# A change to a kernel

A Trainium2 kernel in raw Bass. Each change is traced through the code before it is run; then its result is given, and at the end why.

## The inputs

From the reference program:

~~~python
D_MODEL = 1024
BATCH = 1
SEQ = 256
DEPTH = 2
DEC_BATCH = 8
DEC_SEQ = 4
PAST_LEN = 2048
PAGE_SIZE = 128
N_EVEN = (DEPTH + 1) // 2
N_ODD = DEPTH // 2
CHUNK = 128
EPS = 1e-6
A_HEADS = 4
A_DK = 128
A_DV = 256
A_WIDTH = A_HEADS * A_DV
B_HEADS = 16
B_HEADDIM = 64
B_WIDTH = B_HEADS * B_HEADDIM
B_GROUPS = 2
B_STATE = 128
B_CONV = 4
B_CONV_DIM = B_WIDTH + 2 * B_GROUPS * B_STATE
C_HEADS = 8
C_DK = 128
C_DV = 256
C_WIDTH = C_HEADS * C_DV
ROPE_BASE = 10000.0
D_FF = 2816
FFN_CONV = 3
A_IN = 2 * A_HEADS * A_DK + A_WIDTH + 2 * A_HEADS + A_WIDTH
B_IN = B_WIDTH + B_CONV_DIM + B_HEADS
EVEN_IN = A_IN + B_IN
EVEN_MIX = A_WIDTH + B_WIDTH
ODD_IN = 2 * C_HEADS * C_DK + 2 * C_WIDTH
kernel_name = 'mlstm_ssd_retention_convffn_hybrid_step'
~~~

The reference program's inputs, by name, type and shape:

~~~text
x_prompt: float32 [1, 256, 1024]
x_sample: float32 [8, 4, 1024]
state_mlstm_C: float32 [1, 8, 4, 128, 256]
state_mlstm_n: float32 [1, 8, 4, 128]
state_mlstm_m: float32 [1, 8, 4]
state_ssd_conv: float32 [1, 8, 3, 1536]
state_ssd_h: float32 [1, 8, 16, 64, 128]
state_ret_S: float32 [1, 8, 8, 128, 256]
state_ffn_conv: float32 [2, 8, 2, 5632]
norm_mix_g: float32 [2, 1024]
norm_ffn_g: float32 [2, 1024]
norm_final_g: float32 [1024]
even_w_in: float32 [1, 1024, 5656]
mlstm_igate_b: float32 [1, 4]
mlstm_fgate_b: float32 [1, 4]
mlstm_norm_g: float32 [1, 1024]
ssd_conv_w: float32 [1, 4, 1536]
ssd_conv_b: float32 [1, 1536]
ssd_dt_bias: float32 [1, 16]
ssd_A_log: float32 [1, 16]
ssd_D: float32 [1, 16]
ssd_norm_g: float32 [1, 1024]
even_w_out: float32 [1, 2048, 1024]
odd_w_in: float32 [1, 1024, 6144]
ret_norm_g: float32 [1, 2048]
odd_w_out: float32 [1, 2048, 1024]
ffn_w_up: float32 [2, 1024, 5632]
ffn_conv_w: float32 [2, 3, 5632]
ffn_conv_b: float32 [2, 5632]
ffn_w_down: float32 [2, 2816, 1024]
~~~

## The kernel

This version passes the check below. Parts that the changes do not touch are left out, as marked.

~~~python
import math
from contextlib import ExitStack
import numpy as np
import concourse.bass as bass
from concourse import mybir
F32 = mybir.dt.float32
F32R = mybir.dt.float32r
ALU = mybir.AluOpType
ACT = mybir.ActivationFunctionType
P = 128
D = 1024
KD = D // P
TP, NB, TS = 256, 8, 4
NS = NB * TS
T = TP + NS
EPS = 1e-6
AH, AV = 4, 256
CH, CV = 8, 256
BH, BP, BG = 16, 64, 2
HG = BH // BG
# ... lines 21 to 28 left out
PAIRS, SI0 = BH // 2, 3
LATE = ((0, 1, 2), (3, 4, 5), (6, 7))
TOGETHER = {"a": 1, "r": 2}
# ... lines 32 to 35 left out
BLK = 2 * P + P + NS
# ... lines 37 to 44 left out
PHASES = [("even", EVEN, KD), ("even_out", OUT, 16), ("up0", UP, KD), ("down0", OUT, KF),
          ("odd", ODD, KD), ("odd_out", OUT, 16), ("up1", UP, KD), ("down1", OUT, KF)]
def plan_tiles():
    tiles, start, at = [], {}, 0
# ... lines 49 to 66 left out
def parts():
# ... lines 68 to 79 left out
def _jobs():
# ... lines 81 to 85 left out
    def heads(kind, n, tail=()):
# ... lines 87 to 92 left out
        for h in range(n):
            if kind == "a" and 2 < h + 2 < n:
                job(f"abc{h + 2}", "act")
# ... lines 96 to 118 left out
    for i in range(PAIRS):
        for h in (2 * i + 2, 2 * i + 3):
            if h < BH:
                job(f"sbc{h}", "act")
# ... lines 123 to 150 left out
BEFORE, BANK, BORROWED = {}, {}, {"even": {}, "odd": {}}
def _banks():
    turns = {"mix": [], "even": [], "odd": []}
    for name, _ in JOBS:
        ring = "mix"
        if name.startswith(("xn", "sy", "ass", "ayt")):
            ring = "even"
# ... lines 158 to 166 left out
CONSTS = {}
_at = 0
for _name, _w in (("ident", P), ("ones", P), ("drop", BLK), ("dist", BLK), ("own", NB * NS), ("mine", NB),
                  ("cos", T), ("sin", T), ("retk", 3 * CH), ("retq", CH), ("fold", NS)):
    CONSTS[_name] = (_at, _w)
# ... lines 172 to 183 left out
for _t, _k0, _k1 in parts():
# ... lines 185 to 189 left out
            CHUNK_READ[_c] = ("tile", _t + 1) if _last else ("mid", _mid)
E_OUT, R_IN, R_OUT = (place(START[_p], 0)[0] for _p in ("even_out", "odd", "odd_out"))
def build(nc, xin, wts, consts, starts, vecs, sconv, fconv, c_in, r_in, h_in,
          y_out, c_out, cp_out, m_out, sconv_out, h_out, hp_out, r_out, rp_out, f_out):
    ctx = ExitStack()
    with ctx:
        words = nc.sbuf_bytes_remaining // 4 - 32
        at0 = nc.sbuf_base
        ctx.enter_context(nc.sbuf_tensor("arena", [P, words], F32))
        top = at0 + 4 * words
        class Area:
            def __init__(self, at):
                self.at = (at + 31) // 32 * 32
            def take(self, name, shape, dt=F32):
                t = nc.alloc_sbuf_tensor_at(name, shape, dt, offset=self.at)
                self.at += (int(np.prod(shape[1:])) * 4 + 31) // 32 * 32
                assert self.at <= top, name
                return t
        keep = Area(at0)
        xT = keep.take("xT", [P, KD, T])
        hH = keep.take("hH", [P, KD, T], F32R)
        hL = keep.take("hL", [P, KD, T], F32R)
        hF = keep.take("hF", [P, KD, T])
# ... lines 213 to 218 stand in the diff
        fst = keep.take("fst", [P, 2, 2 * KF, NB, W2])
        at_fout = keep.at
        fout = keep.take("fout", [P, 2 * KF, (NB + 1) * W2])
        sout = keep.take("sout", [P, XB, (NB + 1) * W1])
        xt = nc.alloc_sbuf_tensor_at("xt", [P, D], F32, offset=at_fout)
        rstd = keep.take("rstd", [P, T])
        conv = Area(keep.at)
        pad = conv.take("pad", [P, 4, 320])
        cy = conv.take("cy", [P, 4, 312])
        ffn = Area(conv.at)
        sgate = ffn.take("sgate", [P, 2, 312])
        hidF = ffn.take("hidF", [P, 3, T])
        HH = ffn.take("HH", [P, KF, T], F32R)
        HL = ffn.take("HL", [P, KF, T], F32R)
        att = Area(conv.at)
        E = att.take("E", [P, 2, BLK])
        Sp = att.take("Sp", [P, 2, BLK])
        qTm = att.take("qTm", [P, 2, NB, NS])
        kg = att.take("kg", [P, 2, 2, P])
        kgm = att.take("kgm", [P, NB, P], F32R)
        at_num = att.at
        num = att.take("num", [P, 2, 3, AV + 1])
        at_pout = att.at
        pout = att.take("pout", [P, 2, AV + 1])
        vT = nc.alloc_sbuf_tensor_at("vT", [P, 2, T], F32, offset=att.at)
        yF = att.take("yF", [P, 2, T])
        kgs = att.take("kgs", [P, P])
        kst = att.take("kst", [P, P], F32R)
        vst = att.take("vst", [P, AV + 2], F32R)
        stats = att.take("stats", [P, 3, 6])
        mv = att.take("mv", [P, 3, 2])
        sm = att.take("sm", [P, 8, 3])
        st = [att.take(f"st{i}", [P, 4, AV + 1]) for i in range(3)]
        early = Area(keep.at)
        st_a = st + [early.take(f"st{i}", [P, 4, AV + 1]) for i in (3, 4)]
        assert early.at <= conv.at
        ml = Area(att.at)
        qT = ml.take("qT", [P, AH, T])
        kT = ml.take("kT", [P, AH, T])
        vA = ml.take("vA", [P, 3, AH, AV + 1])
        y2 = Area(att.at)
        YH = y2.take("YH", [P, 8, T], F32R)
        YL = y2.take("YL", [P, 8, T], F32R)
        up = Area(y2.at)
        assert ffn.at <= up.at
        upH = up.take("upH", [P, KD, T], F32R)
        upL = up.take("upL", [P, KD, T], F32R)
        even = Area(max(ml.at, y2.at))
        xbcT = even.take("xbcT", [P, XB, T])
        zT = even.take("zT", [P, 8, T])
# ... lines 269 to 282 stand in the diff
        sd = Area(keep.at)
        cm = sd.take("cm", [P, BG, NB, NS])
        bnat = sd.take("bnat", [P, 3, BG, P])
        itmp = sd.take("itmp", [P, GW])
        xws = sd.take("xws", [P, D], F32R)
        bst = sd.take("bst", [P, BG, P], F32R)
        sd.at = max(sd.at, conv.at)
        xdt = sd.take("xdt", [P, 3, D])
        assert sd.at <= at_num
        sd = Area(at_num)
        bm = sd.take("bm", [P, NB, BG, P], F32R)
        sts = [sd.take(f"sts{i}", [P, GW])[:] for i in range(SSLOTS - 4)]
        sts += [hF[:, 2 * i:2 * i + 2, :].rearrange("p a t -> p (a t)")[:, 0:GW] for i in range(4)]
        assert sd.at <= att.at
        sd = Area(at_num)
        rst2 = sd.take("rst2", [P, BG, T])
        sd = Area(att.at)
        pst = nc.alloc_sbuf_tensor_at("pst", [P, 2, GW], F32, offset=sd.at)
        E2 = sd.take("E2", [P, 4, BLK])
        cbm = sd.take("cbm", [P, BG, BLK])
        assert sd.at <= ml.at
        odd = Area(att.at)
        rqT = odd.take("rqT", [P, CH, T])
        rkT = odd.take("rkT", [P, CH, T])
        rvA = odd.take("rvA", [P, 3, CH, CV])
        st_r = st + [odd.take(f"st{i}r", [P, 4, AV + 1]) for i in (3, 4)]
        gT = nc.alloc_sbuf_tensor_at("gT", [P, 8, T], F32, offset=keep.at)
# ... lines 310 to 312 left out
        def const(name):
            at, w = CONSTS[name]
            return cst[:, at:at + w]
        def v(name, i=0, p=P):
            return vec[0:p, VECS[name][0] + i:VECS[name][0] + i + 1]
        ident, ones, dist = (const(n) for n in ("ident", "ones", "dist"))
        own = const("own").rearrange("p (b l) -> p b l", b=NB)
        mine, fold = const("mine"), const("fold")
# ... lines 321 to 326 left out
        def sem(name):
            return ctx.enter_context(nc.semaphore(name))
        resets_in, kgm_ready, cm_ready = sem("resets_in"), sem("kgm_ready"), sem("cm_ready")
        x_in = [sem(f"x_in{i}") for i in range(2)]
        const_in, table_in, vec_in = sem("const_in"), sem("table_in"), sem("vec_in")
        sst_in, fst_in = sem("sst_in"), sem("fst_in")
        raw_in = [sem(f"raw_in{i}") for i in range(RING)]
        st_in = [sem(f"st_in{i}") for i in range(SLOTS)]
        st_out = [sem(f"st_out{i}") for i in range(SLOTS)]
        sts_in = [sem(f"sts_in{i}") for i in range(SSLOTS)]
        sts_out = [sem(f"sts_out{i}") for i in range(SSLOTS)]
        pout_out = [sem(f"pout_out{i}") for i in range(2)]
        pst_out, fout_out, small_out, y_stored = (sem(n) for n in ("pst_out", "fout_out", "small_out", "y_stored"))
        act_step, dve_step, pool_step = sem("act_step"), sem("dve_step"), sem("pool_step")
        hi_ready, lo_ready, mid_read = sem("hi_ready"), sem("lo_ready"), sem("mid_read")
        gemm_done, mix_done = sem("gemm_done"), sem("mix_done")
        gemm_dve, ssq_ready, tap_done = sem("gemm_dve"), sem("ssq_ready"), sem("tap_done")
        mix_act, mix_dve = sem("mix_act"), sem("mix_dve")
        blank = sem("blank")
        x_ready, sq_ready, rstd_ready = sem("x_ready"), sem("sq_ready"), sem("rstd_ready")
        xhi_ready, xlo_ready = sem("xhi_ready"), sem("xlo_ready")
        zeroed, fill_done, tail_done, conv_done = (sem(n) for n in ("zeroed", "fill_done", "tail_done", "conv_done"))
        silu_done, hid_ready, hidhi_ready, hidlo_ready = (sem(n) for n in ("silu_done", "hid_ready", "hidhi_ready", "hidlo_ready"))
        row_dve, row_act, slab_ready = sem("row_dve"), sem("row_act"), sem("slab_ready")
        exp_ready, drop_ready, qm_ready = sem("exp_ready"), sem("drop_ready"), sem("qm_ready")
        var_ready, inv_ready, yn_ready = sem("var_ready"), sem("inv_ready"), sem("yn_ready")
        yhi_ready, ylo_ready = sem("yhi_ready"), sem("ylo_ready")
        xws_ready, e_ready, xw_ready = sem("xws_ready"), sem("e_ready"), sem("xw_ready")
        dec_ready, bm_ready = sem("dec_ready"), sem("bm_ready")
        zq_ready, sq2_ready, srs_ready, yg_ready = (sem(n) for n in ("zq_ready", "sq2_ready", "srs_ready", "yg_ready"))
        rope_ready, y_ready, si_ready = sem("rope_ready"), sem("y_ready"), sem("si_ready")
# ... lines 358 to 363 stand in the diff
        class Steps:
            def __init__(self, eng, own_sem):
                self.eng, self.own, self.count, self.last = eng, own_sem, {}, None
            def do(self, ins, s=None):
                s = self.own if s is None else s
                self.count[s.name] = self.count.get(s.name, 0) + 1
                ins.then_inc(s, 1)
                self.last = (s, self.count[s.name])
            def settle(self):
                self.eng.wait_ge(*self.last)
        def wait_tile(eng, t):
            eng.wait_ge(gemm_done, t + 1)
        def wait_tile_empty(eng, t):
            eng.wait_ge(gemm_dve, t + 1)
        def wait_job(eng, name):
            eng.wait_ge(mix_done, JOB[name] + 1)
        def wait_empty(eng, name):
            n = JOB[name]
            eng.wait_ge(mix_act if JOBS[n][1] == "act" else mix_dve, JOB_EMPTIED[n])
        def wait_read(eng, c):
            kind, n = CHUNK_READ[c]
            eng.wait_ge(gemm_done if kind == "tile" else mid_read, n)
        def smp(ap):
            return ap[:, TP:T].rearrange("p (b t) -> p b t", b=NB)
        def padded(ap, w, at=0):
            s = at + w + TP
            return ap[:, s:s + NB * (w + TS)].rearrange("p (b t) -> p b t", b=NB)
        def bc(ap, axis, n):
            a = ap.unsqueeze(axis)
            return a.broadcast_to([*a.shape[:axis], n, *a.shape[axis + 1:]])
# ... lines 394 to 396 left out
        T0 = START["even"]
# ... lines 398 to 411 left out
        def _(sp):
# ... lines 413 to 425 left out
            def heads(kind, count, first, w):
                for h in range(count):
# ... lines 428 to 430 left out
                    for x in range(2):
                        n = 2 * hg + x
                        wait_empty(sp, f"{kind}ss{h}.{4 * x + 3}")
                        dst, _ = state_dram(n, True)
                        sp.dma_start(dst, state(n)[:, :, 0:w]).then_inc(st_out[n % SLOTS], 16)
# ... lines 436 to 441 left out
            for i in range(2):
                half = slice(i * KD // 2, (i + 1) * KD // 2)
# ... lines 444 to 451 left out
            sp.dma_start(resets[0:BH], starts).then_inc(resets_in, 16)
# ... lines 453 to 495 left out
        def _(pe):
            mm = nc.tensor.matmul
            def tiles(ts, rhs, operand=None, k0=0, k1=None):
# ... lines 499 to 506 left out
                for k in range(k0, k1):
                    if operand is not None:
                        pe.wait_ge(operand[0], operand[1] + k + 1)
                    for t in ts:
# ... lines 511 to 517 left out
                        mm(out, h, xh, start=(k == 0), stop=False)
                        mm(out, h, xl, start=False, stop=False)
                        last = mm(out, lo, xh, start=False, stop=(k == K - 1))
# ... lines 521 to 537 left out
                turn_of[0] += 1
                if BEFORE[name] is not None:
                    wait_empty(pe, BEFORE[name])
                elif BANK[name][0] != "mix":
                    t = START[BANK[name][0] + "_out"] - 4
                    wait_tile_empty(pe, t + (BANK[name][1] - t) % 4)
                return mb(name)
            def norm(n):
                out = free_bank(f"norm{n}")[:, 0:T]
                pe.wait_ge(ssq_ready, n + 1)
                mm(out, ones, hF[:, 0, :], start=True, stop=True).then_inc(mix_done, 1)
            def operand_of(n):
                return lambda k: (H[n][0][:, k, :], H[n][1][:, k, :])
            def turn(name, src):
                out = free_bank(name)
                for g, (a, n) in enumerate(((0, P), (P, P), (TP, NS))):
                    last = nc.tensor.transpose(out[0:n, g * P:(g + 1) * P], src[:, a:a + n], ident)
                last.then_inc(mix_done, 1)
            def turn_back(name, src):
                out = free_bank(name)
                for g, (a, n) in enumerate(((0, P), (P, P), (TP, NS))):
                    last = nc.tensor.transpose(out[:, a:a + n], src(g)[0:n], ident[0:n, 0:n])
                last.then_inc(mix_done, 1)
            def scores(out, k, q):
# ... lines 562 to 575 stand in the diff
                    pe.wait_ge(rope_ready, CH + h + 1)
                out = free_bank(f"{kind}sc{h}")
                scores(out, k, q).then_inc(mix_done, 1)
                turn(f"{kind}kn{h}", k)
            def middle(kind, h, hg, va, w, ahead):
                s = Sp[:, hg % 2, :]
                out = free_bank(f"{kind}oi{h}")
                pe.wait_ge(qm_ready, hg + 1)
                for b in range(NB):
                    n = 2 * hg + b // 4
                    pe.wait_ge(st_in[n % SLOTS], 16 * (n // SLOTS + 1))
                    last = mm(out[QUAD[b % 4], 0:w], qTm[:, hg % 2, b, :], state(n)[:, b % 4, 0:w],
                              start=(b < 4), stop=(b >= 4))
                last.then_inc(mix_done, 1)
                wait_empty(pe, f"{kind}sc{h}")
                out = free_bank(f"{kind}o0{h}")
                mm(out[:, 0:w], s[:, 0:P], va(0), start=True, stop=True).then_inc(mix_done, 1)
                out = free_bank(f"{kind}o1{h}")
                mm(out[:, 0:w], s[:, P:TP], va(0), start=True, stop=False)
                mm(out[:, 0:w], s[:, TP:TP + P], va(1), start=False, stop=True).then_inc(mix_done, 1)
                out = free_bank(f"{kind}sp{h}")
                wait_empty(pe, f"{kind}kn{h}")
                mm(out[:, 0:w], kg[:, hg % 2, 0, :], va(0), start=True, stop=False)
                mm(out[:, 0:w], kg[:, hg % 2, 1, :], va(1), start=False, stop=True).then_inc(mix_done, 1)
# ... lines 600 to 602 left out
                mm(out[0:NS, 0:w], s[0:NS, TP + P:BLK], va(2)[0:NS], start=True, stop=False)
                wait_empty(pe, f"{kind}oi{h}")
                mm(out[0:NS, 0:w], fold, num[:, hg % 2, 2, 0:w], start=False, stop=True).then_inc(mix_done, 1)
                pe.wait_ge(kgm_ready, hg + 1)
                pe.wait_ge(vst_ready, hg + 1)
                even, m = w + w % 2, TOGETHER[kind]
                for b in range(m - 1, NB, m):
                    out = free_bank(f"{kind}ss{h}.{b}")
                    for i in range(m):
                        last = mm(out[:, i * even:(i + 1) * even], kgm[STACK, b - m + 1 + i, :], vst[STACK, 0:even],
                                  start=True, stop=True)
                    last.then_inc(mix_done, 1)
# ... lines 615 to 630 left out
                    tiles([t0 + i], operand_of(n))
                for i in range(KD):
                    tiles([START[f"down{l}"] + i], lambda k: (HH[:, k, :], HL[:, k, :]),
                          (hidlo_ready, KF * l) if i == 0 else None)
            def qk_a(h):
                return qT[:, h, :], kT[:, h, :]
            def gate_columns():
                pe.wait_ge(slab_ready, 1)
                for s in range(2):
                    turn(f"col{s}", slab[:, s, :])
                out = free_bank("adec")
                for h in range(AH):
                    last = mm(out[:, h * NB:(h + 1) * NB], ident[0:AH, h:h + 1].broadcast_to([AH, P]),
                              rsm[0:AH, 2, 0:NB], start=True, stop=True)
                last.then_inc(mix_done, 1)
                out = free_bank("sdec")
                mm(out[:, 0:NB * BH], ones[0:BH, :], dg[0:BH, :, :].rearrange("p b h -> p (b h)"),
                   start=True, stop=True).then_inc(mix_done, 1)
            pe.wait_ge(blank, 1)
            for _ in range(WARM):
                mm(bank[0][:, 0:T], rstd[:, 0:P], rstd[:], start=True, stop=True)
            tiles([T0, T0 + 1], operand_of(0), (xlo_ready, 0))
            for t in range(T0 + 2, START["even_out"]):
                if t == COLS:
# ... lines 655 to 660 stand in the diff
                    row_max(2)
                tiles([t], operand_of(0))
                if t == T0 + 2:
                    pe.wait_ge(const_in, 16)
                    norm(0)
                if 9 <= t <= 16:
                    wait_tile_empty(pe, t - 1)
                    turn(f"v{t - 9}", vT[:, (t - 9) % 2, :])
            heads("a", AH, 0, qk_a, lambda g, h: vA[:, g, h, :], AV + 1)
            pe.wait_ge(silu_done, XB)
            for g in range(BG):
                out = free_bank(f"cb{g}")
                scores(out, xbcT[:, 8 + g, :], xbcT[:, 10 + g, :]).then_inc(mix_done, 1)
# ... lines 674 to 680 stand in the diff
                turn(f"xn{i}", xbcT[:, i, :])
            back("a", AH - 1, AH - 1)
            def sy(i):
                out = free_bank(f"sy{i}")
                pe.wait_ge(e_ready, 2 * i + 2)
                pair = [(slice(e * BP, (e + 1) * BP), slice((2 * i + e) * BP, (2 * i + e + 1) * BP), E2[:, (2 * i + e) % 4, :])
                        for e in range(2)]
                for half, x, e in pair:
                    mm(out[half, 0:TP], xdt[:, 0, x], e[:, 0:TP], start=True, stop=False)
                for half, x, e in pair:
                    mm(out[half, P:TP], xdt[:, 1, x], e[:, TP:TP + P], start=False, stop=False)
                for half, x, e in pair:
                    last = mm(out[half, TP:T], xdt[0:NS, 2, x], e[0:NS, TP + P:BLK], start=False, stop=True)
                last.then_inc(mix_done, 1)
            def si(g):
                out = free_bank(f"si{g}")
                pe.wait_ge(cm_ready, 1)
                for b in range(NB):
                    n = g * NB + b
                    pe.wait_ge(sts_in[n % SSLOTS], 16 * (n // SSLOTS + 1))
                    last = mm(out[QUAD[b % 4], :], cm[:, g, b, :], sts[n % SSLOTS], start=(b < 4), stop=(b >= 4))
                last.then_inc(mix_done, 1)
            def sx(g):
                out = free_bank(f"sx{g}")
                pe.wait_ge(si_ready, g + 1)
                for i in range(4):
                    last = mm(out[:, i * NS:(i + 1) * NS], itmp[:, i * P:(i + 1) * P], fold, start=True, stop=True)
                last.then_inc(mix_done, 1)
            def sp_(g):
                sl = slice(g * GW, (g + 1) * GW)
                out = free_bank(f"sp{g}")
                mm(out[:, :], bnat[:, 0, g, :], xdt[:, 0, sl], start=True, stop=False)
                mm(out[:, :], bnat[:, 1, g, :], xdt[:, 1, sl], start=False, stop=True).then_inc(mix_done, 1)
            def su(g, b):
                sl = slice(g * GW, (g + 1) * GW)
                out = free_bank(f"su{g}.{b}")
                mm(out[:, :], bm[STACK, b, g, :], xws[STACK, sl], start=True, stop=True).then_inc(mix_done, 1)
            for i in range(PAIRS):
                for h in (2 * i + 2, 2 * i + 3):
                    if h < BH:
                        sbc(h)
# ... lines 722 to 746 left out
            for g in range(BG):
                out = free_bank(f"sn{g}")
                for i in range(4):
                    pe.wait_ge(sq2_ready, 4 * g + i + 1)
                    last = mm(out[:, 0:T], ones, xbcT[:, 4 * g + i, :], start=(i == 0), stop=(i == 3))
                last.then_inc(mix_done, 1)
# ... lines 753 to 777 left out
        def _(eng):
# ... lines 779 to 781 left out
            def split(upto):
                while at[0] <= min(upto, CHUNKS - 1):
# ... lines 784 to 787 left out
                    s.do(act(wh[:, c % RING, :], raw[:, c % RING, :], ACT.Copy), hi_ready)
                    at[0] += 1
            def rsqrt(dst, src, n, ready):
                s.do(act(dst, src, ACT.Ln, scale=1.0 / n, bias=eps[0:dst.shape[0]]))
                s.settle()
                s.do(act(dst, dst, ACT.Exp, scale=-0.5), ready)
# ... lines 794 to 796 left out
            def high_and_square(n, i):
                if n < 4:
                    s.do(act(H[n][0][:, i, :], xT[:, i, :], ACT.Copy, scale=v(f"norm{n}", i)), xhi_ready)
# ... lines 800 to 812 left out
            def norm(n):
# ... lines 814 to 816 left out
                s.do(act(rstd[:], mb(f"norm{n}")[:, 0:T], ACT.Ln, scale=1.0 / D, bias=eps), mix_act)
                s.settle()
                s.do(act(rstd[:], rstd[:], ACT.Exp, scale=-0.5), rstd_ready)
            def first_tap(n, t, x, width, tap, bias):
                wait_tile_empty(eng, t)
                eng.wait_ge(fill_done, n + 1)
                s.do(act(cy[:, n % 4, 0:width], x[:, 0:width], ACT.Identity, scale=tap, bias=bias), tap_done)
            def y_high(n, dst, src):
                s.do(act(dst, src, ACT.Copy), yhi_ready)
            def weights(kind, h, hg):
# ... lines 827 to 829 left out
                if kind == "a":
                    wait_job(eng, f"abc{h}")
                    b = mb(f"abc{h}")
                    s.do(act(E[:, sl, 0:TP], b[:, 0:TP], ACT.Exp, bias=cols[:, 0, h:h + 1]))
                    s.do(act(E[:, sl, TP:TP + P], b[:, TP:TP + P], ACT.Exp, bias=cols[:, 1, h:h + 1]))
                    s.do(act(E[0:NS, sl, TP + P:BLK], b[0:NS, TP + P:BLK], ACT.Exp, bias=cols[0:NS, 2, h:h + 1]), mix_act)
                else:
                    s.do(act(E[:, sl, :], dist, ACT.Exp, scale=LOG_GAMMA[h]), exp_ready)
# ... lines 838 to 842 left out
            def keys(kind, h, hg):
                wait_job(eng, f"{kind}kn{h}")
                b = mb(f"{kind}kn{h}")
                def wk(g, n):
                    if kind == "a":
                        return cols[0:n, g, 96 + h:97 + h]
                    return const("retk")[0:n, g * CH + h:g * CH + h + 1]
                for g in range(2):
                    s.do(act(kg[:, hg % 2, g, :], b[:, g * P:(g + 1) * P], ACT.Copy, scale=wk(g, P)))
                if hg:
                    eng.wait_ge(kgm_ready, hg)
                for dst in (kst[ROW[0]], kst[ROW[2]], kgs[0:NS]):
                    s.do(act(dst, b[0:NS, TP:TP + P], ACT.Copy, scale=wk(2, NS)), mix_act if dst.dtype == F32 else kst_hi)
            def inverse(hg):
# ... lines 857 to 859 left out
                s.do(act(sm[:, 6, :], sm[:, 5, :], ACT.Exp, scale=-0.5), inv_ready)
            def heads(kind, count, first, Y, w, values):
# ... lines 862 to 864 left out
                if kind == "a":
                    s.do(act(vst[STACK, AV + 1:AV + 2], ones[STACK, 0:1], ACT.Copy, scale=0.0))
                for h in range(count):
# ... lines 868 to 871 left out
                    wq = cols[:, 2, 32 + h:33 + h] if kind == "a" else const("retq")[:, h:h + 1]
                    s.do(act(num[:, hg % 2, 2, 0:w], mb(f"{kind}oi{h}")[:, 0:w], ACT.Copy, scale=wq), mix_act)
                    for g in range(2):
                        wait_job(eng, f"{kind}o{g}{h}")
                        s.do(act(num[:, hg % 2, g, 0:w], mb(f"{kind}o{g}{h}")[:, 0:w], ACT.Copy), mix_act)
# ... lines 877 to 881 left out
                    s.do(act(pout[:, hg % 2, 0:w], mb(f"{kind}sp{h}")[:, 0:w], ACT.Copy), mix_act)
                    if h:
                        wait_job(eng, f"{kind}ss{h - 1}.{NB - 1}")
                    for row in ROW[0:2]:
                        s.do(act(vst[row, 0:w], values(h), ACT.Copy), vst_hi)
# ... lines 887 to 899 left out
            def ffn(l):
                t0 = START[f"up{l}"]
                split(last_chunk(t0 + 1) + 3)
                norm(2 * l + 1)
                def silu(j):
                    eng.wait_ge(conv_done, XB + 2 * KF * l + 2 * j + 1)
                    if j >= 2:
                        eng.wait_ge(hid_ready, KF * l + j - 1)
                    s.do(act(sgate[:, j % 2, 0:304], cy[:, 2 * (j % 2), 0:304], ACT.Silu), silu_done)
                def high(j):
                    eng.wait_ge(hid_ready, KF * l + j + 1)
                    s.do(act(HH[:, j, :], hidF[:, j % 3, :], ACT.Copy), hidhi_ready)
                for i in range(2 * KF + 4):
                    if i < 2 * KF:
                        split(last_chunk(t0 + i) + 3)
                    if 1 <= i <= 2 * KF:
                        m = i - 1
                        n = XB + 2 * KF * l + m
                        if m % 2 and m >= 4:
                            eng.wait_ge(hid_ready, KF * l + m // 2 - 1)
                        first_tap(n, t0 + m, pad[:, n % 4, 1:], 304, v("fcw", (2 * KF * l + m) * 3),
                                  v("fcb", 2 * KF * l + m))
                    if i % 2 and 5 <= i < 2 * KF + 5:
                        high((i - 5) // 2)
                    if i % 2 and 3 <= i < 2 * KF + 3:
                        silu((i - 3) // 2)
                out_tiles(f"down{l}", 2 * l + 2)
# ... lines 927 to 932 stand in the diff
                s.do(act(rsm[0:AH, 2, 0:NB], rsm[0:AH, 2, 0:NB], ACT.Exp))
                s.do(act(slab[96:96 + BH, 1, :], rows[0:BH, 2, :], ACT.Exp, scale=-1.0))
                s.do(act(slab[64:64 + BH, 1, :], ac[0:BH, :], ACT.Exp))
                s.do(act(rsm[0:BH, 3, 0:NB], smp(ac[0:BH, :])[:, :, TS - 1], ACT.Exp), row_act)
            def silu_x(i):
                eng.wait_ge(conv_done, i + 1)
                s.do(act(xbcT[:, i, 0:TP], cy[:, i % 4, 0:TP], ACT.Silu))
                s.do(act(smp(xbcT[:, i, :]), padded(cy[:, i % 4, :], W1, -W1)[:, :, W1:], ACT.Silu), silu_done)
            log_and_exp()
            eng.wait_ge(vec_in, 16)
            for i in range(KD):
                if i % (KD // 2) == 0:
                    eng.wait_ge(x_in[i // (KD // 2)], 16)
                s.do(act(hH[:, i, :], xT[:, i, :], ACT.Copy, scale=v("norm0", i)), xhi_ready)
                if i % (KD // 2) == 1:
                    split(i // (KD // 2))
            for i in range(KD):
                s.do(act(hF[:, i, :], xT[:, i, :], ACT.Square), sq_ready)
                if i == 3:
                    split(2)
# ... lines 953 to 959 stand in the diff
                if kind in ("og", "z"):
                    wait_tile_empty(eng, t)
                if kind == "gates":
                    log_and_exp()
                    eng.wait_ge(row_dve, 1)
                    s.do(act(rows[0:AH, 3, :], rows[0:AH, 3, :], ACT.Exp))
                    s.do(act(rows[0:BH, 4, :], rows[0:BH, 4, :], ACT.Exp))
                    s.do(act(rsm[0:BH, 5, 0:1], v("alog", p=BH), ACT.Exp))
                    s.settle()
                    s.do(act(rows[0:AH, 3, :], rows[0:AH, 3, :], ACT.Ln, bias=1.0))
                    s.do(act(rows[0:BH, 4, :], rows[0:BH, 4, :], ACT.Ln, bias=1.0), row_act)
                elif kind == "og":
                    s.do(act(hF[:, i, :], hF[:, i, :], ACT.Sigmoid))
                elif kind == "z":
                    s.do(act(zT[:, i, :], zT[:, i, :], ACT.Silu))
                elif kind == "xbc":
                    first_tap(i, t, pad[:, i % 4, :], 312, v("scw", 4 * i), v("scb", i))
                    if i >= 2:
                        silu_x(i - 2)
            for t in range(T0, START["even_out"]):
                split(last_chunk(t) + 3)
                if TILES[t - 1][1:3] == ("og", 2):
                    gate_exponentials()
# ... lines 983 to 994 left out
            for g in range(BG):
                wait_job(eng, f"cb{g}")
                b = mb(f"cb{g}")
                s.do(act(cbm[:, g, 0:TP + P], b[:, 0:TP + P], ACT.Copy))
                s.do(act(cbm[0:NS, g, TP + P:BLK], b[0:NS, TP + P:BLK], ACT.Copy), mix_act)
# ... lines 1000 to 1002 left out
            for g in range(BG):
                wait_job(eng, f"bn{g}")
                b = mb(f"bn{g}")
                s.do(act(bnat[:, 0:2, g, :], b[:, 0:TP].rearrange("p (g n) -> p g n", g=2), ACT.Copy))
                s.do(act(bst[ROW[0], g, :], b[0:NS, TP:TP + P], ACT.Copy), bst_hi)
                s.do(act(bst[ROW[2], g, :], b[0:NS, TP:TP + P], ACT.Copy), bst_hi)
                s.do(act(bnat[0:NS, 2, g, :], b[0:NS, TP:TP + P], ACT.Copy), mix_act)
            for h in range(BH):
                wait_job(eng, f"sbc{h}")
                if h >= 4:
                    wait_job(eng, f"sy{(h - 4) // 2}")
                b, x = mb(f"sbc{h}"), E2[:, h % 4, :]
# ... lines 1015 to 1017 left out
                s.do(act(x[0:NS, TP + P:BLK], b[0:NS, TP + P:BLK], ACT.Exp, bias=cols[0:NS, 2, c:c + 1]), mix_act)
                if h == 1:
                    back("a", AH - 1, YA)
                if h in (10, 11):
                    eng.wait_ge(xt_ready, 1)
                    s.do(act(xws[ROW[h - 10], :], xt[0:NS, :], ACT.Copy), xst_hi)
            for g in range(BG):
                wait_job(eng, f"sp{g}")
                s.do(act(pst[:, g, :], mb(f"sp{g}")[:, :], ACT.Copy), mix_act)
# ... lines 1027 to 1031 left out
            for g in range(BG):
                wait_job(eng, f"sn{g}")
                s.do(act(rst2[:, g, :], mb(f"sn{g}")[:, 0:T], ACT.Ln, scale=1.0 / GW, bias=eps), mix_act)
                s.settle()
                s.do(act(rst2[:, g, :], rst2[:, g, :], ACT.Exp, scale=-0.5), srs_ready)
# ... lines 1037 to 1069 left out
        def _(eng):
# ... lines 1071 to 1075 left out
            def split(upto):
                while at[0] <= min(upto, CHUNKS - 1):
# ... lines 1078 to 1081 left out
                    do(tt(wl[:, c % RING, :], raw[:, c % RING, :], wh[:, c % RING, :].bitcast(F32), ALU.subtract), lo_ready)
                    at[0] += 1
            def low(n, i):
                eng.wait_ge(xhi_ready, KD * n + i + 1)
                hi, lo = H[n]
                do(stt(out=lo[:, i, :], in0=xT[:, i, :], scalar=v(f"norm{n}", i), in1=hi[:, i, :].bitcast(F32),
                       op0=ALU.mult, op1=ALU.subtract), xlo_ready)
# ... lines 1089 to 1100 left out
            def scaled(t, dst):
                wait_tile(eng, t)
                do(tt(dst, bank[t % 4][:, 0:T], rstd[:], ALU.mult), gemm_dve)
# ... lines 1104 to 1110 left out
            def turned(name, dst):
                wait_job(eng, name)
                b = mb(name)
                do(copy(dst(slice(0, 2), P), b[:, 0:TP].rearrange("p (g n) -> p g n", g=2)))
                do(copy(dst(2, NS), b[0:NS, TP:TP + P]), mix_dve)
# ... lines 1116 to 1118 left out
            def front(kind, h, hg):
                sl = hg % 2
                if kind == "a":
                    wait_empty(eng, f"abc{h}")
# ... lines 1123 to 1128 left out
                do(stt(out=Sp[0:NS, sl, TP + P:BLK], in0=b[0:NS, TP + P:BLK], scalar=KSCALE,
                       in1=E[0:NS, sl, TP + P:BLK], op0=ALU.mult, op1=ALU.mult), mix_dve)
# ... lines 1131 to 1165 left out
            def normalise(kind, h, hg):
# ... lines 1167 to 1173 left out
                for g in range(3):
                    n = NS if g == 2 else P
                    do(ts(num[0:n, sl, g, 0:CV], num[0:n, sl, g, 0:CV], mv[0:n, g, 0:1], sm[0:n, 7, g:g + 1],
                          ALU.subtract, ALU.mult), yn_ready if g == 2 else None)
# ... lines 1178 to 1229 left out
            def gate_rows(t):
                b = bank[t % 4]
                a4, b16 = slice(0, AH), slice(0, BH)
                li, fx, dx, f3, d4, lf, dt = (rows[a4, 0, :], rows[a4, 1, :], rows[b16, 2, :], rows[a4, 3, :],
                                              rows[b16, 4, :], rows[a4, 5, :], rows[b16, 6, :])
# ... lines 1235 to 1237 left out
                do(tt(dx, b[64:64 + BH, 0:T], rstd[b16], ALU.mult), gemm_dve)
# ... lines 1239 to 1241 left out
                do(ts(dx, dx, v("dtb", p=BH), None, ALU.add))
# ... lines 1243 to 1246 left out
                do(stt(out=lf, in0=fx, scalar=0.0, in1=f3, op0=ALU.min, op1=ALU.subtract))
# ... lines 1248 to 1251 left out
                do(copy(slab[32:32 + BH, 1, :], dt))
                do(ts(rows[b16, 7, :], dt, rsm[b16, 5, 0:1], -1.0, ALU.mult, ALU.mult))
# ... lines 1254 to 1257 left out
                cum = rows[a4, 8, :]
                do(scan(out=cum, data0=kp[a4], data1=lf, initial=0.0, op0=ALU.mult, op1=ALU.add))
                do(scan(out=ac[b16, :], data0=kp[b16], data1=rows[b16, 7, :], initial=0.0, op0=ALU.mult, op1=ALU.add))
                settle()
                do(ts(slab[b16, 1, :], ac[b16, :], -1.0, None, ALU.mult))
                a = slab[a4, 0, :]
                do(tt(a, li, cum, ALU.subtract))
# ... lines 1265 to 1270 left out
                M = rows[a4, 1, :]
# ... lines 1272 to 1278 left out
                do(ts(nM[a4, :], M, -1.0, None, ALU.mult))
                do(tt(rows[a4, 3, :], cum, M, ALU.add))
                settle()
                do(copy(rsm[a4, 1, 0:1], rows[a4, 3, TP - 1:TP]))
                do(copy(rsm[a4, 1, 1:NB + 1], smp(rows[a4, 3, :])[:, :, TS - 1]))
                do(tt(smp(rows[a4, 4, :]), bc(m0, 2, TS), smp(M), ALU.subtract))
                do(ts(rows[a4, 5, 0:TP], a[:, 0:TP], ends[:, 0:1], None, ALU.subtract))
                do(tt(smp(rows[a4, 5, :]), smp(a), bc(ends[:, 1:NB + 1], 2, TS), ALU.subtract))
                do(tt(rsm[a4, 2, 0:NB], m0, ends[:, 1:NB + 1], ALU.subtract))
                do(ts(rows[b16, 2, 0:TP], ac[b16, 0:TP], ac[b16, TP - 1:TP], None, ALU.subtract))
                do(tt(smp(rows[b16, 2, :]), smp(ac[b16, :]), bc(smp(ac[b16, :])[:, :, TS - 1], 2, TS), ALU.subtract), row_dve)
# ... lines 1290 to 1292 left out
                do(ts(slab[96:96 + AH, 0, :], rows[a4, 5, :], KSCALE, None, ALU.mult))
                do(tt(dg[b16], bc(rsm[b16, 3, 0:NB], 2, BH), bc(ident[b16, 0:BH], 1, NB), ALU.mult), slab_ready)
            def gate_columns():
                for c in range(2):
                    wait_job(eng, f"col{c}")
                    at = P + 64 if c else 32
                    wide = BH if c else AH
# ... lines 1300 to 1305 left out
                do(copy(sdec[:], mb("sdec")[:, 0:NB * BH].rearrange("p (b h) -> p b h", b=NB)), mix_dve)
# ... lines 1307 to 1388 left out
            for i in range(PAIRS + 1):
                for h in (2 * i, 2 * i + 1):
                    if h < BH:
                        wait_empty(eng, f"sbc{h}")
                        x, c = E2[:, h % 4, :], cbm[:, h // HG, :]
                        for part in ((slice(0, P), slice(0, TP + P)), (slice(0, NS), slice(TP + P, BLK))):
# ... lines 1395 to 1403 left out
                if i == SI0 + 1:
                    settle()
                    eng.wait_ge(small_out, 32)
                    do(tt(xt[0:NS, :].rearrange("p (h e) -> p h e", h=BH), xdt[0:NS, 2, :].rearrange("p (h e) -> p h e", h=BH),
                          bc(cols[0:NS, 2, P + 96:P + 96 + BH], 2, BP), ALU.mult), xt_ready)
# ... lines 1409 to 1414 left out
            for g in range(2):
                x = xdt[:, g, :].rearrange("p (h e) -> p h e", h=BH)
                do(tt(x, x, bc(cols[:, g, P + 96:P + 96 + BH], 2, BP), ALU.mult), xw_ready if g else None)
# ... lines 1418 to 1424 left out
            for i in range(9):
# ... lines 1426 to 1431 left out
                if i:
                    eng.wait_ge(yhi_ready, 8 + i)
                    do(tt(YL[:, i - 1, :], zT[:, i - 1, :], YH[:, i - 1, :].bitcast(F32), ALU.subtract), ylo_ready)
# ... lines 1435 to 1439 left out
            cos, sin = const("cos"), const("sin")
# ... lines 1441 to 1476 left out
        def _(eng):
# ... lines 1478 to 1502 left out
            def keep_rows(n, x, dst, w, t):
                wait_tile_empty(eng, t)
                do(copy(dst[:, 0:w], x[:, TP:TP + w]))
                do(copy(dst[:, w:(NB + 1) * w].rearrange("p (b r) -> p b r", b=NB), padded(x, w)[:, :, TS:TS + w]), tail_done)
# ... lines 1507 to 1513 left out
            def back(kind, h, Y):
                for i in range(2):
# ... lines 1516 to 1518 left out
                    do(tt(lo[:, n % 8, :], yF[:, n % 2, :], hi[:, n % 8, :].bitcast(F32), ALU.subtract), ylo_ready)
            def split_keys(kind, h, hg):
# ... lines 1521 to 1523 left out
                do(tt(kst[ROW[1]], kgs[0:NS], kst[ROW[0]].bitcast(F32), ALU.subtract), klo_ready)
# ... lines 1525 to 1528 left out
            def heads(kind, count, first, q, Y, w, values):
                if first:
                    queries(kind, 0, first, q(0))
                for h in range(count):
# ... lines 1533 to 1537 left out
                    do(tt(vst[ROW[2], 0:w], values(h), vst[ROW[0], 0:w].bitcast(F32), ALU.subtract), vst_ready)
# ... lines 1539 to 1545 left out
            def ffn(l):
# ... lines 1547 to 1550 left out
                    if p >= 3:
                        eng.wait_ge(hidlo_ready, KF * l + p - 2)
                    g, u, o = sgate[:, sl, :], cy[:, 2 * sl + 1, :], hidF[:, p % 3, :]
                    do(tt(o[:, 0:TP], g[:, 0:TP], u[:, 0:TP], ALU.mult))
                    do(tt(smp(o), padded(g, W2, -W2)[:, :, W2:], padded(u, W2, -W2)[:, :, W2:],
                          ALU.mult), hid_ready)
                def low(p):
                    eng.wait_ge(hidhi_ready, KF * l + p + 1)
                    do(tt(HL[:, p, :], hidF[:, p % 3, :], HH[:, p, :].bitcast(F32), ALU.subtract), hidlo_ready)
                for i in range(2 * KF + 3):
                    n = XB + 2 * KF * l + i
                    if i < 2 * KF:
                        if l == 1 and i == 0:
                            eng.wait_ge(fout_out, 16)
                        fill(n, pad[:, n % 4, 1:], fst[:, l, i, :, :], W2)
                    if i >= 3:
                        m = i - 3
                        keep_rows(n - 3, pad[:, (n - 3) % 4, 1:], fout[:, m, :], W2, START[f"up{l}"] + m)
                    if i % 2 and i >= 5:
                        hidden((i - 5) // 2)
                    if i % 2 and i >= 7:
                        low((i - 7) // 2)
                hidden(KF - 1)
                for p in range(KF - 2, KF):
# ... lines 1575 to 1580 stand in the diff
            for i in range(XB + 3):
                if i == 4:
                    wait_empty(eng, "sdec")
                    zero_attention()
                    queries("a", 0, 0, qT[:, 0, :])
                    split_keys("a", 0, 0)
                if i < XB:
                    fill(i, pad[:, i % 4, :], sst[:, i], W1)
                if i >= 3:
                    keep_rows(i - 3, pad[:, (i - 3) % 4, :], sout[:, i - 3, :], W1, XBC0 + i - 3)
            eng.wait_ge(slab_ready, 1)
            eng.dma_start(m_out, rsm[0:AH, 1, 0:NB + 1]).then_inc(small_out, 16)
            eng.wait_ge(tail_done, XB)
            eng.dma_start(sconv_out, sout[:]).then_inc(small_out, 16)
            heads("a", AH, 0, lambda h: qT[:, h, :], YA, AV + 1, lambda h: vA[0:NS, 2, h, :])
            settle()
            for i in (3, 4):
                eng.wait_ge(st_out[i], 16)
            for g in range(BG):
                do(tt(cm[:, g], bc(xbcT[:, 10 + g, TP:T], 1, NB), own, ALU.mult), cm_ready if g else None)
            for i in range(2):
                eng.wait_ge(pout_out[i], 16 * (AH // 2))
            for g in range(BG):
                wait_empty(eng, f"bn{g}")
                settle()
                do(tt(bst[ROW[1], g, :], bnat[0:NS, 2, g, :], bst[ROW[0], g, :].bitcast(F32), ALU.subtract))
# ... lines 1607 to 1610 left out
            do(tt(xws[ROW[2], :], xt[0:NS, :], xws[ROW[0], :].bitcast(F32), ALU.subtract), xws_ready)
# ... lines 1612 to 1645 left out
def constants():
    c = np.zeros((P, CONST_W), np.float32)
    def put(name, a):
        at, w = CONSTS[name]
# ... lines 1650 to 1652 left out
    put("ident", np.eye(P))
    put("ones", np.ones((P, P)))
    gap = np.full((P, BLK), -1.0)
    gap[:, 0:TP] = query - key
    gap[:, TP:TP + P] = query[:, :P] - key
    same = ns[:, None] // TS == ns[None, :] // TS
    gap[:NS, TP + P:] = np.where(same, ns[None, :] - ns[:, None], -1)
    put("drop", np.where(gap >= 0, 0, -1e30))
    put("dist", np.where(gap >= 0, gap, 1e9))
    put("own", np.broadcast_to(np.arange(NB)[:, None] == ns[None, :] // TS, (P, NB, NS)))
# ... lines 1663 to 1675 left out
    put("fold", np.arange(P)[:, None] % NS == ns[None, :])
    return c
def starts():
# ... lines 1679 to 1681 left out
    drop = -1e30 * first
    drop[0] = 0
    return np.broadcast_to(np.stack([1 - first, drop]).astype(np.float32), (BH, 2, T))
def kernel(**inputs):
# ... lines 1686 to 1704 left out
    gates[:, 64:64 + BH] = w[:, 5640:5656]
# ... lines 1706 to 1713 left out
        at, n = VECS[name]
# ... lines 1715 to 1735 left out
    h_in = a["state_ssd_h"][0].reshape(NB, BH * BP, P).transpose(0, 2, 1)
# ... lines 1737 to 1757 left out
    h = r["h_out"].transpose(0, 2, 1).reshape(NB, BH, BP, P)
    hp = r["hp_out"].T.reshape(1, BH, BP, P)
# ... lines 1760 to 1765 left out
~~~

## The check

Each version is built for the chip and then run in the instruction-level simulator with its race detector on. The run must end, and the outputs must be finite and agree with the reference within bounds. A version can fail by a data race, a semaphore race, a deadlock, NaN or inf, wrong values, a read of memory that it has not written, or a refusal by the build. The simulator fills memory that was never written with NaN and refuses most reads of bytes that still belong to an earlier tile.

## Change 1, to the kernel above

~~~diff
--- before.py
+++ after.py
@@ -213,6 +213,7 @@
         raw = keep.take("raw", [P, RING, CHUNK * P])
         wh = keep.take("wh", [P, RING, CHUNK * P], F32R)
         wl = keep.take("wl", [P, RING, CHUNK * P], F32R)
+        at_cst = keep.at
         cst = keep.take("cst", [P, CONST_W])
         vec = keep.take("vec", [P, VEC_W])
         sst = keep.take("sst", [P, XB, NB, W1])
@@ -269,14 +270,17 @@
         cols = even.take("cols", [P, 3, 2 * P])
         adec = even.take("adec", [P, AH, NB])
         sdec = even.take("sdec", [P, NB, BH])
-        nM = even.take("nM", [P, T])
-        drop = even.take("drop", [P, BLK], F32R)
+        nMS = even.take("nMS", [P, BLK], F32R)
+        acS = even.take("acS", [P, BLK], F32R)
         identR = even.take("identR", [P, P], F32R)
-        ac = even.take("ac", [P, T])
+        foldR = even.take("foldR", [P, NS], F32R)
+        drop = nc.alloc_sbuf_tensor_at("drop", [P, BLK], F32R, offset=at_cst + 4 * CONSTS["drop"][0])
         rsm = even.take("rsm", [P, 6, 16])
         rw = Area(conv.at)
         slab = rw.take("slab", [P, 2, T])
         rows = rw.take("rows", [P, 9, T])
+        nM = rw.take("nM", [P, T])
+        ac = rw.take("ac", [P, T])
         dg = rw.take("dg", [P, NB, BH])
         resets = rw.take("resets", [P, 2, T])
         assert rw.at <= at_pout
@@ -358,6 +362,9 @@
         ROW = [slice(i * NS, (i + 1) * NS) for i in range(3)]
         QUAD = [slice(i * NS, (i + 1) * NS) for i in range(4)]
         STACK = slice(0, 3 * NS)
+        rows_hi, parts_ready = sem("rows_hi"), sem("parts_ready")
+        PARTS = slice(0, 2 * NS)
+        PIECES = ((slice(0, TP), slice(0, TP)), (slice(TP, BLK), slice(P, T)))
         kst_hi, klo_ready = sem("kst_hi"), sem("klo_ready")
         vst_hi, vst_ready = sem("vst_hi"), sem("vst_ready")
         xt_ready, xst_hi, bst_hi = sem("xt_ready"), sem("xst_hi"), sem("bst_hi")
@@ -562,14 +569,13 @@
                 mm(out[:, 0:TP], k[:, 0:P], q[:, 0:TP], start=True, stop=True)
                 mm(out[:, TP:TP + P], k[:, P:TP], q[:, P:TP], start=True, stop=True)
                 return mm(out[0:NS, TP + P:BLK], k[:, TP:T], q[:, TP:T], start=True, stop=True)
-            def log_rows(name, rows, n, h):
+            def log_rows(name, parts, h):
                 out = free_bank(name)
-                one = ident[0:n, h:h + 1].broadcast_to([n, P])
+                one = foldR[PARTS, h:h + 1].broadcast_to([2 * NS, P])
                 mm(out[:, 0:BLK], identR[:], drop[:], start=True, stop=False)
-                mm(out[:, 0:TP], one, rows[0:n, 0:TP], start=False, stop=False)
-                mm(out[:, TP:BLK], one, rows[0:n, P:T], start=False, stop=True).then_inc(mix_done, 1)
+                mm(out[:, 0:BLK], one, parts[PARTS], start=False, stop=True).then_inc(mix_done, 1)
             def row_max(h):
-                log_rows(f"abc{h}", nM, AH, h)
+                log_rows(f"abc{h}", nMS, h)
             def front(kind, h, qk):
                 q, k = qk(h)
                 if kind == "r":
@@ -655,6 +661,7 @@
                     gate_columns()
                 if t == FRONT:
                     pe.wait_ge(drop_ready, 1)
+                    pe.wait_ge(parts_ready, 4)
                     row_max(0)
                     row_max(1)
                     front("a", 0, qk_a)
@@ -674,7 +681,7 @@
             for g in range(BG):
                 turn(f"bn{g}", xbcT[:, 8 + g, :])
             def sbc(h):
-                log_rows(f"sbc{h}", ac, BH, h)
+                log_rows(f"sbc{h}", acS, h)
             sbc(0)
             sbc(1)
             for i in range(3):
@@ -927,6 +934,9 @@
             def gate_exponentials():
                 log_and_exp()
                 eng.wait_ge(row_dve, 2)
+                for x, dst, n in ((nM, nMS, AH), (ac, acS, BH)):
+                    for to, of in PIECES:
+                        s.do(act(dst[0:n, to], x[0:n, of], ACT.Copy), rows_hi)
                 s.do(act(slab[64:64 + AH, 0, :], rows[0:AH, 3, :], ACT.Exp, scale=-1.0))
                 s.do(act(slab[32:32 + AH, 0, TP:T], rows[0:AH, 4, TP:T], ACT.Exp))
                 s.do(act(rows[0:AH, 5, :], rows[0:AH, 5, :], ACT.Exp))
@@ -953,7 +963,10 @@
             split(5)
             norm(0)
             eng.wait_ge(table_in, 16)
+            for dst in (nMS, acS):
+                s.do(act(dst[:], const("drop"), ACT.Copy, scale=0.0))
             s.do(act(drop[:], const("drop"), ACT.Copy))
+            s.do(act(foldR[:], fold, ACT.Copy))
             s.do(act(identR[:], ident, ACT.Copy), drop_ready)
             def finish(t):
                 kind, i = TILES[t][1:3]
@@ -1575,6 +1588,11 @@
                     low(p)
                 eng.wait_ge(tail_done, XB + 2 * KF * (l + 1))
                 eng.dma_start(f_out[l], fout[:]).then_inc(fout_out, 16)
+            eng.wait_ge(rows_hi, 4)
+            for x, dst, n in ((nM, nMS, AH), (ac, acS, BH)):
+                for to, of in PIECES:
+                    do(tt(dst[NS:NS + n, to], x[0:n, of], dst[0:n, to].bitcast(F32), ALU.subtract), parts_ready)
+            settle()
             eng.wait_ge(sst_in, 16)
             eng.wait_ge(fst_in, 16)
             eng.wait_ge(table_in, 16)
~~~

### Trace

1. Hunks in order.
   - `at_cst` marks where `cst` starts.
   - `nM` and `ac` leave area `even` for `rw`. `nMS` and `acS` ([P, 416], F32R) and `foldR` ([P, 32]) join `even`. `drop` becomes an alias of the `drop` columns of `cst`.
   - New semaphores `rows_hi` and `parts_ready`; new slices `PARTS` = 0:64 and `PIECES`.
   - `log_rows` changes from one F32R matmul plus two fp32 matmuls to two F32R matmuls over 416 columns.
   - PE adds a wait on `parts_ready` at `FRONT`.
   - `sbc` reads `acS`.
   - ACT adds four hi copies in `gate_exponentials`, two zeroing copies and a `foldR` copy.
   - Pool adds four subtractions before its convolution loop.

2. Space. `even` loses 288+416+288 = 992 floats and gains 416+416+32 = 864, so it shrinks. `rw` holds 576 (slab) + 2592 (rows) + 288 + 288 + 128 (dg) + 576 (resets) = 4448 floats. The limit `at_pout` lies at E 832 + Sp 832 + qTm 512 + kg 512 + kgm 1024 + num 1544 (1542 padded) = 5256 floats. The assert holds.

3. Column mapping. `PIECES` sends 0:256 to 0:256, and source 128:288 (160 wide) to 256:416 (160 wide). The old code added `rows[0:n, P:T]` into `TP:BLK`, the same columns. The output is 416 fp32, inside one 512-word bank. `start=True` over 0:BLK is followed by an accumulation over the same 0:BLK, so every column is set and then added to.

4. Selection. `fold[p, j]` is 1 where p % 32 == j. Column h over partitions 0:64 picks rows h and 32+h. For h = 0 these are 0 and 32; for h = 3 (last of a) 3 and 35; for h = 15 (last of s) 15 and 47. Hi is written to 0:n and lo to `NS:NS + n`, with n = 4 or 16, so hi plus lo is broadcast. Question: are the remaining rows of 0:64 ever written? The matmul multiplies them by 0, and NaN would survive. `for dst in (nMS, acS): s.do(act(dst[:], const("drop"), ACT.Copy, scale=0.0))` writes all 128 partitions and 416 columns. -1e30 times 0 is -0, finite. NaN is excluded.

5. The alias of `drop`. Its offset is `at_cst` + 4·256 bytes, element aligned, and its 416 columns match the table entry. The two zeroing copies read `const("drop")` before `act(drop[:], const("drop"), ACT.Copy)` rewrites it in place. The in-place source and destination are identical. `eng.wait_ge(table_in, 16)` precedes all three, as it did for the old read. The printed code shows no other reader of `const("drop")`.

6. Ordering of the hi part. `eng.wait_ge(row_dve, 2)` precedes the copies. `nM` and `ac` are written in `gate_rows` before its final instruction, which increments `row_dve`. The zeroing and hi writes are both on ACT, with `s.settle()` in the gates branch between them.
   Pool waits `rows_hi` 4: two buffers times two pieces is 4. It reads hi at partitions 0:n and `x[0:n]`, and writes at 32. That is SBUF only, the shape already used in `kst[ROW[1]]` from `kgs[0:NS]`. The bytes at 32:32+n were zeroed by earlier ACT work, covered by `rows_hi`.
   Each Pool subtraction depends only on ACT and DVE results, so two neighbouring Pool instructions share no data.

7. PE side. `parts_ready` gets 4 increments and PE waits 4 before `row_max(0)`. `drop_ready` is on `identR`, the last of the ACT copies, so `foldR` and `drop` are complete too. `sbc` comes later on PE, so `acS` is covered by the same wait.

8. New overlap: `nM` occupies floats 3168:3456 and `ac` 3456:3744 from `conv.at`, under `kgm` (2688:3712) and the head of `num` (from 3712). Does anything write there before the last read? Pool's own reads end before its `settle()`. `zero_attention()` comes after `wait_empty(eng, "sdec")`. sdec needs `slab_ready`, whose DVE instruction consumes `rsm[.., 3, ..]`, produced by ACT's exponential of `ac` that carries `row_act`. So ACT's reads of `ac` are complete. PE reads the stacked copies now, not `nM` or `ac`. `dg` and `resets` move to 3744:3872 and 3872:4448, under `num`; `dg` is read by the sdec matmul and `resets` by DVE before `row_dve` 2. ACT writes `num` in `heads`, later than that.

9. Later tenants of the `even` bytes. From `att.at`, `nMS` and `acS` lie at about 12076:12908. The odd `st_r` slots reach about 12808. Formerly `drop` (about 12364:12780) and `identR` sat there, read by the same `log_rows` group up to `sbc(15)`. The lifetime to respect is unchanged. `upH`/`upL` end near 9216, short of it.

10. Deadlock. Pool now blocks on `rows_hi` before `fill(0)`. `rows_hi` comes from `gate_exponentials`, run when `TILES[t - 1][1:3] == ("og", 2)`. If an xbc tile were finished on ACT before that, `first_tap` would wait `fill_done` for ever. The tile order is in left-out lines. What is printed: Pool already waits at i == 4 for sdec and then for the head-0 keys at `FRONT`, so xbc tiles from 4 on must follow `FRONT`; tiles 0 to 3 are not settled by printed lines. PE's wait at `FRONT` needs Pool's subtractions, which precede every Pool wait on xbc tiles, so that adds no cycle of its own.

11. Legality and precision. All matmul operands of `log_rows` are F32R and written by instructions with F32R output. The new stationary operand is a zero-step broadcast of one F32R column; the old one was a zero-step fp32 column. The Trainium skill does not say that a zero step is refused for F32R. The lo part restores what hi loses, as for weights and keys, so the exponents stay accurate.

12. Weighing. No certain fault appears. The riskiest new access is the reuse of `kgm`/`num` bytes for `nM` and `ac`, closed by Pool's `settle()` and `wait_empty(eng, "sdec")`. The remaining doubts are xbc placement before og 2 (a hang) and the broadcast F32R weight (a refusal). The forecast is a pass.

Verdict before the run: it passes the check (chance of passing: 80 in 100).

### Result

The version passed the check. It also gave the right result on a Trainium2 chip.

## Why change 1 passed

A near version failed with a data race:

~~~text
RaceCondition: Serialization hazard (Pool instruction with Q7 core 0 writing SBUF partitions 32-47 then Pool instruction with Q7 core 2 writing SBUF partitions 32-47): the earlier instruction is Pool instruction #22 and engine Pool is only synchronized with Pool instructions through #16 when the current instruction issues; two Q7 cores both reading, or both writing, the same 16 SBUF partitions at the same time can corrupt data and hang the Pool engine (seen on trn2 hardware). Make the Pool engine wait for the earlier instruction's completion before it issues the current one.
Earlier instruction:
[cut]
~~~

From that version to this one:

~~~diff
--- before.py
+++ after.py
@@ -1593,4 +1593,5 @@
                 for to, of in PIECES:
                     do(tt(dst[NS:NS + n, to], x[0:n, of], dst[0:n, to].bitcast(F32), ALU.subtract), parts_ready)
+            settle()
             eng.wait_ge(sst_in, 16)
             eng.wait_ge(fst_in, 16)
~~~

The change adds four Pool subtractions whose output is `dst[NS:NS + n, to]`, starting at partition 32. Q7 cores are counted from the operand's start partition, so core 0 writes the block 32-47 there. An instruction writing all 128 partitions from 0 gives that block to core 2.

The rule comes from the message: two Q7 cores both writing the same 16 partitions at the same time can corrupt data and hang Pool, so Pool must wait for the earlier completion. No shared bytes are needed. The GPSIMD page of the Trainium skill supports the premise that consecutive Pool instructions are no barrier between cores.

The added `settle()` is `self.eng.wait_ge(*self.last)`, here `parts_ready` at 4, which needs all four subtractions complete. Without it, the three waits that follow concern only `sst_in`, `fst_in` and `table_in`. The near version's message fits: core 0, then core 2, both writing 32-47, with instruction #22 not yet waited for. The message is cut before naming the pair. Likely they are a subtraction and the first full-height write that `fill` makes to `pad`; the body of `fill` is left out. No chip run of the near version is shown.

The trace in hindsight. Step 8 and step 12 reached the deciding line, `settle()`, but credited it with guarding the bytes of `nM` and `ac`. The core overlap was never considered. Step 6 closed the Pool neighbours with "share no data", which does not exclude this hazard.

Step 6 is false in "its final instruction, which increments `row_dve`": the last instruction of `gate_rows` increments `slab_ready`, and `row_dve` sits on the earlier `smp(rows[b16, 2, :])` subtraction.

Step 10 rested on left-out tile order. The result settles its hang doubt and step 11's doubt about a zero-step F32R operand.

To carry over. When a change adds Pool instructions whose operands start at a partition other than 0, check that a wait or an explicit drain on Pool covers their completion before the next instruction in which a different core, counted from its own start, covers the same 16 partitions, both reading or both writing, even in another buffer.
